# A change to a kernel

A Trainium2 kernel in raw Bass. Each change is traced through the code before it is run; then its result is given, and at the end why.

## The inputs

From the reference program:

~~~python
D_MODEL = 1024
BATCH = 1
SEQ = 512
DEPTH = 2
BLOCK_Q = 128
EPS = 1e-6
SB_HEADS = 8
SB_HEAD_DIM = 64
MLA_HEADS = 8
MLA_Q_LORA = 256
MLA_KV_LORA = 128
MLA_NOPE = 64
MLA_ROPE = 32
MLA_V = 64
ROPE_THETA = 10000.0
DSA_HEADS = 8
DSA_HEAD_DIM = 64
IDX_HEADS = 8
IDX_DIM = 32
TOPK_MAX = 256
REL_BUCKETS = 32
REL_MAX_DIST = 128
N_BRANCH = 3
BRANCH_WIDTH = 512
IN_SIZES = (SB_HEADS * SB_HEAD_DIM, SB_HEADS * SB_HEAD_DIM, SB_HEADS * SB_HEAD_DIM,
            MLA_Q_LORA, MLA_KV_LORA, MLA_ROPE,
            DSA_HEADS * DSA_HEAD_DIM, DSA_HEAD_DIM, DSA_HEAD_DIM,
            IDX_HEADS * IDX_DIM, IDX_DIM, IDX_HEADS,
            BRANCH_WIDTH, BRANCH_WIDTH, BRANCH_WIDTH,
            N_BRANCH * D_MODEL)
D_IN = sum(IN_SIZES)
kernel_name = 'hybrid_sb_mla_dsa_gated_block'
_gather_rows = jax.vmap(lambda a, i: a[i])
_drawn_inputs = setup_inputs
def setup_inputs(seed: int = 0) -> dict:
    key = jax.random.key(seed)
    ks = jax.random.split(key, 17)
    f32 = jnp.float32
    def nrm(k, shape, scale):
        return jax.random.normal(k, shape, f32) * scale
    def gain(k, shape):
        return 1.0 + 0.02 * jax.random.normal(k, shape, f32)
    x = jax.random.normal(ks[0], (BATCH, SEQ, D_MODEL), f32)
    offset = jax.random.randint(ks[1], (BATCH, 1), 0, 1024, dtype=jnp.int32)
    positions = offset + jnp.arange(SEQ, dtype=jnp.int32)[None, :]
    return {
        'x': x,
        'positions': positions,
        'norm_g': gain(ks[2], (DEPTH, D_MODEL)),
        'w_in': nrm(ks[3], (DEPTH, D_MODEL, D_IN), D_MODEL ** -0.5),
        'mla_q_norm_g': gain(ks[4], (DEPTH, MLA_Q_LORA)),
        'mla_kv_norm_g': gain(ks[5], (DEPTH, MLA_KV_LORA)),
        'mla_w_uq': nrm(ks[6], (DEPTH, MLA_Q_LORA, MLA_HEADS * (MLA_NOPE + MLA_ROPE)), MLA_Q_LORA ** -0.5),
        'mla_w_ukv': nrm(ks[7], (DEPTH, MLA_KV_LORA, MLA_HEADS * (MLA_NOPE + MLA_V)), MLA_KV_LORA ** -0.5),
        'mla_q_g': gain(ks[8], (DEPTH, MLA_NOPE + MLA_ROPE)),
        'mla_k_g': gain(ks[9], (DEPTH, MLA_NOPE + MLA_ROPE)),
        'dsa_q_g': gain(ks[10], (DEPTH, DSA_HEAD_DIM)),
        'dsa_k_g': gain(ks[11], (DEPTH, DSA_HEAD_DIM)),
        'rel_bias': nrm(ks[12], (REL_BUCKETS, DSA_HEADS), 0.5),
        'gate_b': nrm(ks[13], (DEPTH, N_BRANCH, D_MODEL), 0.02),
        'w_branch': nrm(ks[14], (DEPTH, N_BRANCH, BRANCH_WIDTH, D_MODEL), BRANCH_WIDTH ** -0.5),
        'w_out': nrm(ks[15], (DEPTH, D_MODEL, D_MODEL), D_MODEL ** -0.5),
    }
def setup_inputs(seed=0):
    import zlib
    import numpy as np
    out = dict(_drawn_inputs(seed))
    spreads = {}
    factors = {'norm_g': 3.956,
     'mla_q_norm_g': 8.0,
     'mla_kv_norm_g': 8.0,
     'mla_q_g': 8.0,
     'mla_k_g': 8.0,
     'dsa_q_g': 8.0,
     'dsa_k_g': 8.0,
     'gate_b': 8.0}
    for name, (base, spread) in spreads.items():
        noise = np.random.default_rng([zlib.crc32(name.encode()), seed]).standard_normal(out[name].shape)
        drawn = base * np.exp(spread * noise) if base else spread * noise
        out[name] = __import__('jax').numpy.asarray(drawn.astype(out[name].dtype))
    for name, factor in factors.items():
        out[name] = (out[name] * factor).astype(out[name].dtype)
    return out
~~~

## The kernel

This version passes the check below. Parts that the changes do not touch are left out, as marked.

~~~python
from contextlib import ExitStack
import math
import numpy as np
import concourse.bass as bass
from concourse import mybir
ALU = mybir.AluOpType
ACT = mybir.ActivationFunctionType
F32 = mybir.dt.float32
F32R = mybir.dt.float32r
BF16 = mybir.dt.bfloat16
I32 = mybir.dt.int32
AX_X = mybir.AxisListType.X
P = 128
D = 1024
S = 512
DEPTH = 2
KT = D // P
ST = S // P
HEADS = 8
# ... lines 20 to 29 left out
SIZES = dict(sa_q=512, sa_k=512, sa_v=512, c_q=Q_LORA, c_kv=KV_LORA, k_pe=ROPE, ds_q=512, ds_k=HD,
             ds_v=HD, ix_q=HEADS * IDX_DIM, ix_k=IDX_DIM, ix_w=HEADS, z=3 * BW, g=3 * D)
# ... lines 32 to 52 left out
def constants():
# ... lines 54 to 57 left out
    ones = np.ones((P, P))
    per_head = (r[:, None] // HD == r[None, :] // HD) * 1.0
    first_qk = (r[:, None] < QK) * np.ones((P, P))
    big_eye = eye * -MASKED
    causal = np.where(r[None, :] > r[:, None], -1.0, 0.0)
    mats = np.concatenate([eye, suffix, all_later, ones, per_head, first_qk], 1)
# ... lines 64 to 90 left out
INDEX_UNITS = [(h, t) for h in range(HEADS) for t in range(1, ST)]
N_STICK = HEADS * ST
N_SOFT = 2 * HEADS * ST
# ... lines 94 to 105 left out
STEPS = N_STICK // 2
# ... lines 107 to 124 left out
        self.sem, self.name, self.known, self.layer = sem, name, known, layer
        self.n, self.events = 0, {}
    def tick(self, *event, by=1):
        self.n += by
        self.events[self.layer.l, event] = self.n
        return self.sem, by
# ... lines 131 to 134 left out
    def at(self, *event):
        return self.of(self.layer.l, *event)
# ... lines 137 to 140 left out
def build(nc, x, positions, norm_g, w_in, q_norm_g, kv_norm_g, w_uq, w_ukv, mla_q_g, mla_k_g,
          dsa_q_g, dsa_k_g, rel_bias, gate_b, w_branch, w_out, consts, out, bias_dram, known):
    signals = {}
    layer = Layer()
    ctx = ExitStack()
    with ctx:
# ... lines 147 to 154 left out
        def place(name, shape, dt, at=None):
# ... lines 156 to 165 left out
        eye, suffix_f, all_later_f, ones, per_head, first_qk = (
# ... lines 167 to 173 left out
        cos_sin = sb("cos_sin", [P, S])
# ... lines 175 to 190 left out
        ds_k = sb("ds_k", [P, S])
        ds_v = sb("ds_v", [P, ST, HD])
        ix_w = sb("ix_w", [P, ST, HEADS])
        score = sb("score", [P, STRIPS])
        chosen_at = cursor[0]
        chosen = sb("chosen", [P, STRIPS], BF16)
        sa_q_at = cursor[0]
        sa_q = sb("sa_q", [P, 4, S])
        sa_k = sb("sa_k", [P, 4, S])
        sa_v_at = cursor[0]
        sa_v = sb("sa_v", [P, ST, BW])
        tile_bytes = S * 4
        q_head = place("q_head", [P, 2, S], F32, sa_q_at)[0]
        q_rs = place("q_rs", [P, S], F32, sa_q_at + 2 * tile_bytes)[0]
        kp_sq = place("kp_sq", [P, S], F32, sa_q_at + 3 * tile_bytes)[0]
        k_head = place("k_head", [P, K_RING, S], F32, sa_q_at + 4 * tile_bytes)[0]
        v_b = place("v_b", [P, ST, BW], F32, sa_v_at)[0]
        y_dsa = place("y_dsa", [P, 4, S], F32, sa_v_at)[0]
        lora_at = cursor[0]
        cq_hi = sb("cq_hi", [P, 2, S], F32R)
        cq_lo = sb("cq_lo", [P, 2, S], F32R)
        ckv_hi = sb("ckv_hi", [P, S], F32R)
        ckv_lo = sb("ckv_lo", [P, S], F32R)
        bias = place("bias", [P, 2, STRIPS], F32, lora_at)[0]
        norm_at = cursor[0]
        norm_sq = sb("norm_sq", [P, S])
# ... lines 217 to 223 stand in the diff
        sp_hi, at = place("sp_hi", [P, 2, STRIPS], F32R, at)
        gain_row = place("gain_row", [P, D], F32, at)[0]
        stick_a, end = place("stick_a", [P, 2, S], F32, at)
        probs, at = place("probs", [P, PR, S], F32, tmp_at)
        probs_even, at = place("probs_even", [P, STRIPS], F32, at)
        probs_odd, at = place("probs_odd", [P, ODD, S], F32, at)
        probs_dsa = place("probs_dsa", [P, DSA_RING, S], F32, sa_q_at)[0]
        ix_q_hi, at = place("ix_q_hi", [P, 2, S], F32R, tmp_at)
        ix_q_lo, at = place("ix_q_lo", [P, 2, S], F32R, at)
        ix_k, at = place("ix_k_parts", [P, S], F32R, at)
        ix_relu, at = place("ix_relu", [P, 3, S], F32, at)
        ix_k_low, at = place("ix_k_low", [2 * IDX_DIM, S], F32R, at)
        assert at <= end, at - end
        ix_q = place("ix_q_parts", [P, HEADS, S], F32R, y_at)[0]
        soft4 = place("soft4", [P, S], F32, chosen_at)[0]
        soft = [soft3[:, 0, :], soft3[:, 1, :], soft3[:, 2, :], soft4[:, :]]
        sp_lo = place("sp_lo", [P, 4 * S], F32R, y_at + 4 * S * 4)[0]
        def lo_strip(o, kt, w):
            if o == 0:
                return sp_lo[:, SOFF[kt]:SOFF[kt] + w]
            return sp_lo[:, STRIPS + SOFF[kt] - S:STRIPS + SOFF[kt] - S + w] if kt else sp_tail[:, 0:w]
        cursor[0] = end
        assert cursor[0] <= base + arena_bytes, cursor[0] - base
        br_hi, at = place("br_hi", [P, 4, S], F32R, u_at)
        br_lo, at = place("br_lo", [P, 4, S], F32R, at)
        merged, at = place("merged", [P, KT, S], F32, at)
        assert at <= sa_v_at, (at, sa_v_at)
        gate, at = place("gate", [P, 4, S], F32, sa_v_at + 4 * S * 4)
        z_sig, at = place("z_sig", [P, 2, S], F32, at)
        m_lo, at = place("m_lo", [P, KT, S], F32R, at)
# ... lines 254 to 258 left out
        pos_f, at = place("pos_f", [P, S], F32, norm_at)
        edge, at = place("edge", [P, P], F32, at)
        step_f, at = place("step_w", [P, 32], F32, at)
        prev_f, at = place("prev_w", [P, 32], F32, at)
        step_b, at = place("step_parts", [P, 3, 32], BF16, at)
# ... lines 264 to 273 left out
        bank = [ctx.enter_context(nc.psum_tensor(f"bank{i}", [P, S], F32)) for i in range(8)]
# ... lines 275 to 280 left out
        setup_dve = signal("setup_dve")
# ... lines 282 to 298 left out
        dense = signal("dense")
        act_evac = signal("act_evac")
        dve_evac = signal("dve_evac")
# ... lines 302 to 316 left out
        sp_split = signal("sp_split")
# ... lines 318 to 341 left out
        dense_tiles = (["k_pe", "ix_q0"]
                       + ["sa_q0", "sa_q1", "sa_k0", "sa_k1"] + FILL
                       + ["qh0", "qh1"] + [t for p in range(1, HEADS // 2) for t in (f"kp{p}", f"qh{2 * p}", f"qh{2 * p + 1}")])
# ... lines 345 to 351 left out
        def dbank(tile):
            if tile in ("ix_q1", "kp0"):
                return bank[2]
            if tile.startswith("kp"):
                return bank[TILE["qh0"] % 2]
            if tile.startswith("qh") and tile != "qh0":
                return bank[TILE["qh1"] % 2]
            if tile == "z0_0":
                return bank[6]
            i = TILE[tile] - FIRST_GATE
            return bank[TILE[tile] % 2] if i < 0 else bank[GATE_RING[i % 4]]
        def bank_before(tile):
# ... lines 364 to 366 left out
            if tile.startswith("qh") and tile not in ("qh0", "qh1"):
                return (f"qh{int(tile[2]) - 1}",)
            if i in (FIRST_GATE, FIRST_GATE + 1):
                return f"kp{HEADS // 2 - 1}", f"qh{HEADS - 1}"
# ... lines 371 to 416 left out
        def reach_of(e, g, ready):
# ... lines 418 to 422 left out
            e.tensor_scalar(reach_tile(g)[:, 0:w], pos_f[:, 0:w], edge[:, g:g + 1], 1.0, ALU.is_le, ALU.mult
# ... lines 424 to 436 left out
        def _(sp_eng):
            e = sp_eng
            layer.l = 0
            def pieces(name, l):
# ... lines 441 to 453 left out
                if name == "uq":
                    v = slot[:, 0:2 * 8 * P].rearrange("p (c h n) -> p c h n", c=2, h=HEADS)
                    src = w_uq[l].rearrange("(c p) (h n) -> p c h n", p=P, h=HEADS)
# ... lines 457 to 460 left out
                if name == "ukv":
                    src = w_ukv[l].rearrange("p (h n) -> p h n", h=HEADS)
                    v = slot[:, 0:HEADS * P].rearrange("p (c h n) -> p c h n", c=2, h=HEADS)
# ... lines 464 to 505 left out
            e.wait_ge(*setup_dve.at("steps_zero"))
# ... lines 507 to 517 left out
            def load_gains():
                with nc.allow_non_contiguous_dma(reason="one gain per partition, once"):
# ... lines 520 to 541 left out
            for layer.l in range(DEPTH):
# ... lines 543 to 546 left out
                e.wait_ge(*dense.at(f"qh{HEADS - 1}"))
# ... lines 548 to 562 left out
        def slab_size(name):
            if name == "small":
                return KT * SMALL
            if name == "ukv":
                return HEADS * P
            return KT * 2 * P
        def last_use(name):
# ... lines 570 to 577 left out
            if name == "uq":
                return dense, (f"qh{HEADS - 1}",)
            if name == "ukv":
                return dense, (f"kp{HEADS // 2 - 1}",)
# ... lines 582 to 611 left out
        soft_units = ([("mla", h, t) for h in range(HEADS) for t in range(ST)]
                      + [("dsa", 2 * pair + o, t) for pair in range(HEADS // 2) for t in range(ST) for o in range(2)])
# ... lines 614 to 641 left out
        def _(pe):
# ... lines 643 to 675 left out
            for layer.l in range(DEPTH):
# ... lines 677 to 681 left out
                def tile_bank(tile):
                    if tile == "ix_q1":
                        return dbank(tile)
                    if tile == "kp0":
                        pe.wait_ge(*stick_prob.at(N_STICK - 3))
                        return dbank(tile)
# ... lines 688 to 690 left out
                    return dbank(tile)
# ... lines 692 to 698 left out
                def project(tile, name, a, m, width=2 * P, part=None, rows=slice(0, S)):
                    b = dbank(tile) if part == 1 or rows.stop <= S // 2 else tile_bank(tile)
# ... lines 701 to 730 left out
                for s in range(ST):
                    mm = pe.transpose(bank[WEIGHTS][:, s * IDX_DIM:(s + 1) * IDX_DIM], norm_out[r, s * P:(s + 1) * P], eye[r, r])
# ... lines 733 to 871 left out
                uq = [w[:, SLAB_NO["uq"] % RING, 0:16 * P].rearrange("p (c h n) -> p c h n", c=2, h=HEADS) for w in (w_hi, w_lo)]
                ukv = [w[:, SLAB_NO["ukv"] % RING, 0:HEADS * P] for w in (w_hi, w_lo)]
                def values_b(s):
# ... lines 875 to 880 left out
                    three(b[:, :], [(ckv_hi[:, q], ckv_lo[:, q], ukv[0][:, HEADS * NOPE:], ukv[1][:, HEADS * NOPE:])]
                          ).then_inc(*dense.tick(f"v_b{s}"))
                def prep_q(h):
                    if h == 0:
                        use("uq")
                        pe.wait_ge(*dve_evac.at("c_q1lo"))
                    b = tile_bank(f"qh{h}")
                    three(b[:, :], [(uq[0][:, c, h, :], uq[1][:, c, h, :], cq_hi[:, c, :], cq_lo[:, c, :]) for c in range(2)]
                          ).then_inc(*dense.tick(f"qh{h}"))
# ... lines 890 to 896 left out
                def norm_q(h):
                    pe.wait_ge(*act_evac.at(f"qh{h}sq"))
                    if h >= 2:
                        pe.wait_ge(*act_evac.at(f"qh{h - 1}ln" if h % 2 else f"kp{h // 2}ln"))
                    norm(f"qh{h}", first_qk, q_sq if h else soft[0])
                def norm_k(p):
                    pe.wait_ge(*pool_work.at(f"kp{p}sq"))
                    pe.wait_ge(*act_evac.at(f"qh{2 * p - 1 if p else 0}ln"))
                    norm(f"kp{p}", per_head, kp_sq)
                def norm_tile(tile):
# ... lines 907 to 913 left out
                    pe.wait_ge(*act_evac.at(tile + "sq"))
                    if tile == "c_q0":
                        norm(tile, ones, norm_sq, True, False)
                    elif tile == "c_q1":
                        norm(tile, ones, norm_sq, False, True)
                    elif tile == "ds_k":
                        norm(tile, ones, norm_sq, k=HD)
                    else:
                        norm(tile, ones if tile == "c_kv" else per_head, norm_sq)
                for i in range(STEPS + 2):
                    if i < STEPS:
                        z_of(i)
                    if i == STEPS:
# ... lines 927 to 929 left out
                    if i == STEPS + 1:
# ... lines 931 to 935 left out
                    if 1 <= i <= STEPS:
                        suffix_of(i - 1)
                    if NORM_AT.get(i - 1) == "ds_k":
# ... lines 939 to 941 left out
                        for s in range(ST):
                            mm = pe.transpose(bank[NORM][:, s * HD:(s + 1) * HD], norm_out[r, s * P:(s + 1) * P], eye[r, r])
                        mm.then_inc(*norm_sum.tick("ds_v"))
                    if i == STEPS:
# ... lines 946 to 951 left out
                    if i == STEPS + 1:
                        values_b(1)
                        prep_q(1)
                def s_of(u):
# ... lines 956 to 968 left out
                    if br == "mla":
                        if u == 1:
                            pe.wait_ge(*dve_evac.at("kh1"))
                        if t == 0:
                            pe.wait_ge(*dve_evac.at(f"qh{h}rope"))
                            pe.wait_ge(*pool_work.at(f"kh{h}rope"))
                            pe.wait_ge(*dve_evac.at(f"kh{h}"))
                        pe.matmul(b[:, 0:w], q_head[:, h % 2, q], k_head[:, h % K_RING, 0:w], start=True, stop=True)
# ... lines 977 to 1032 left out
                for i in range(N_MLA):
# ... lines 1034 to 1037 left out
                    if h % 2 == 0 and t == 0 and h + 2 < HEADS:
                        prep_k(h // 2 + 1)
                    if t == 2 and h + 2 < HEADS:
# ... lines 1041 to 1045 left out
                    if h % 2 == 0 and t == 2 and h + 2 < HEADS:
                        norm_k(h // 2 + 1)
                    if t == 3 and h + 2 < HEADS:
# ... lines 1049 to 1051 left out
                def first_z(a, b):
                    if a == 0:
                        use("z0_0")
                        pe.wait_ge(*act_evac.at(f"qh{HEADS - 1}ln"))
                    mm = three(dbank("z0_0")[:, :], [(hslab("z0_0", k, 0, P), hslab("z0_0", k, 0, P, False),
# ... lines 1057 to 1135 left out
        def _(e):
            layer.l = 0
            def stats_of(s):
                sq, ln, rs = (stat[:, i + s:i + s + 1] for i in (0, 4, 8))
                e.wait_ge(*(x_new.before(1, s) if layer.l else x_in[s].at()))
                e.activation(x_sq[:, :], x_sb[:, s, :], ACT.Square, accum_out=sq).then_inc(*x_stat.tick("sq", s))
                e.wait_ge(*x_stat.at("sq", s))
                e.activation(ln, sq, ACT.Ln, bias=stat[:, 60:61], scale=1.0 / D).then_inc(*x_stat.tick("ln", s))
                e.wait_ge(*x_stat.at("ln", s))
                e.activation(rs, ln, ACT.Exp, scale=-0.5).then_inc(*x_stat.tick("rs", s))
# ... lines 1146 to 1158 left out
            e.wait_ge(*setup_dve.at("c0"))
# ... lines 1160 to 1169 left out
            for layer.l in range(DEPTH):
                gain = gains[:, layer.l, :]
# ... lines 1172 to 1174 left out
                e.activation(k_pe_sq[0:32, :], dbank("k_pe")[64:96, :], ACT.Square).then_inc(*act_evac.tick("k_pe low"))
                e.activation(k_pe_sq[64:96, :], dbank("k_pe")[64:96, :], ACT.Square).then_inc(*act_evac.tick("k_pe"))
                if layer.l == 0:
                    e.copy(k_rope[64:P, :], dbank("k_pe")[64:P, :]).then_inc(*act_evac.tick("k_pe raw"))
                    bias_copies(0, 2)
                hi(2)
                def copy_sa(part, j):
                    e.wait_ge(*dense.at(f"{part}{j}"))
                    dst = sa_q if part == "sa_q" else sa_k
                    e.copy(dst[:, j, :], dbank(f"{part}{j}")[:, :]).then_inc(*act_evac.tick(f"{part}{j}"))
# ... lines 1185 to 1242 left out
                    hi(6)
                for s in range(ST):
                    e.wait_ge(*dense.at("sa_v", 1, s))
                    e.copy(sa_v[:, s, :], bank[2 + s][:, :]).then_inc(*act_evac.tick("sa_v", s))
                hi(7)
                def rs_of(tile, n, dst, scale=1.0):
                    e.wait_ge(*norm_sum.at(tile))
                    e.activation(dst, bank[3 if tile == LAST_NORM else NORM][:, :], ACT.Ln, bias=stat[:, 60:61], scale=1.0 / n
                                 ).then_inc(*act_evac.tick(tile + "ln"))
                    e.wait_ge(*act_evac.at(tile + "ln"))
                    b = 0.0 if scale == 1.0 else stat[:, 61:62] if scale == HD ** -0.5 else stat[:, 62:63]
                    e.activation(dst, dst, ACT.Exp, scale=-0.5, bias=b).then_inc(*act_evac.tick(tile + "rs"))
                def sq_q(h):
                    e.wait_ge(*dense.at(f"qh{h}"))
                    if h:
                        e.wait_ge(*norm_sum.at(f"qh{h - 1}"))
                        e.wait_ge(*norm_sum.at(LAST_NORM))
                    else:
                        e.wait_ge(*sp_split.at(N_STICK - 4))
                    e.activation(q_sq[:, :] if h else soft[0], dbank(f"qh{h}")[:, :], ACT.Square
                                 ).then_inc(*act_evac.tick(f"qh{h}sq"))
                def sq_k(p):
                    e.wait_ge(*dense.at(f"kp{p}"))
                    if p:
                        e.wait_ge(*norm_sum.at(f"kp{p - 1}"))
# ... lines 1268 to 1274 stand in the diff
                        e.wait_ge(*dve_evac.at(NORMED[-2]))
                    else:
                        e.wait_ge(*dve_evac.at(f"kh{2 * p - 1}"))
                        e.wait_ge(*pool_work.at(f"kh{2 * p - 1}rope"))
                    rs_of(f"kp{p}", QK, k_rs[:, :])
                def softplus(p):
                    for u, o, pair, kt, w in stick_units(p):
                        v = soft[u % 4][:, 0:w]
                        e.wait_ge(*stick_clip.at(u))
                        e.activation(v, v, ACT.Exp).then_inc(*stick_exp.tick("exp", u))
                        e.wait_ge(*stick_exp.at("exp", u))
                        e.activation(v, v, ACT.Ln, bias=1.0).then_inc(*stick_exp.tick("ln", u))
                def rounded(p, head=None):
                    for u, o, pair, kt, w in stick_units(p):
                        if head not in (None, o):
                            continue
                        e.wait_ge(*sp_masked.at(u))
                        if kt == ST - 1 and pair:
                            e.wait_ge(*stick_sum.at(2 * p - 1))
                        e.copy(sp_hi[:, o, SOFF[kt]:SOFF[kt] + w], soft[u % 4][:, 0:w]).then_inc(*sp_rounded.tick(u))
                def stick_probs(p, head=None):
                    for u, o, pair, kt, w in stick_units(p):
                        if head not in (None, o):
                            continue
                        e.wait_ge(*stick_sum.at(u))
# ... lines 1300 to 1303 left out
                def tile_done(tile):
# ... lines 1305 to 1309 left out
                    if tile == "ds_q2":
                        e.wait_ge(*dve_evac.at("c_q1lo"))
# ... lines 1312 to 1316 left out
                    e.activation(norm_sq[r, :], dbank(tile)[r, :], ACT.Square).then_inc(*act_evac.tick(tile + "sq"))
                    if tile == "c_q0":
                        e.copy(cq_out[0][:, :], dbank(tile)[:, :]).then_inc(*act_evac.tick(tile))
# ... lines 1320 to 1322 left out
                def norm_scale(tile):
# ... lines 1324 to 1333 left out
                    rs_of(tile, n, norm_rs[:, :], HD ** -0.5 if tile.startswith("ds_q") else 1.0)
                for i in range(STEPS):
# ... lines 1336 to 1342 left out
                    if i == STEPS - 1:
# ... lines 1344 to 1352 left out
                    if NORM_AT.get(i) in EARLY and i < STEPS - 1:
# ... lines 1354 to 1361 left out
                    if i == 2:
# ... lines 1363 to 1366 left out
                        e.copy(ckv_hi[:, :], norm_out[:, :]).then_inc(*act_evac.tick("ckv_hi"))
                split_part(STEPS, 0)
                split_part(STEPS, 1)
                tile_done(LAST_NORM)
                sq_q(0)
                stick_probs(STEPS - 1)
# ... lines 1373 to 1396 left out
                for i in range(N_MLA):
# ... lines 1398 to 1402 left out
                    if h % 2 and t == 2 and h + 2 < HEADS:
# ... lines 1404 to 1410 left out
                    if h + 2 < HEADS:
# ... lines 1412 to 1441 left out
                for n in range(3):
                    for m in range(4):
# ... lines 1444 to 1447 left out
                        e.activation(z_sig[:, m % 2, :], dbank(f"z{n}_{m}")[:, :], ACT.Sigmoid).then_inc(*gate_sig.tick("z", n, m))
# ... lines 1449 to 1454 left out
                    for half in range(2):
                        for m in range(4):
# ... lines 1457 to 1461 left out
                            e.activation(gate[:, m, :], dbank(f"g{n}_{mm}")[:, :], ACT.Sigmoid,
                                         bias=gain[:, N_GAINS + g:N_GAINS + 1 + g]).then_inc(*gate_sig.tick(f"g{n}_{mm}"))
# ... lines 1464 to 1491 left out
        def _(e):
            layer.l = 0
            def xn_of(s):
                stats, mine = x_stat, dve_stat
                sq, r0, v, t, r = (stat[:, i + s:i + s + 1] for i in (0, 8, 24, 28, 12))
                e.wait_ge(*stats.at("rs", s))
                e.tensor_scalar(v, sq, 1.0 / D, EPS, ALU.mult, ALU.add).then_inc(*mine.tick("rms v", s))
                e.tensor_tensor(t, r0, r0, ALU.mult).then_inc(*mine.tick("rms t0", s))
                e.wait_ge(*mine.at("rms t0", s))
                e.tensor_tensor(t, t, v, ALU.mult).then_inc(*mine.tick("rms t1", s))
                e.wait_ge(*mine.at("rms t1", s))
                e.tensor_scalar(t, t, -0.5, 1.5, ALU.mult, ALU.add).then_inc(*mine.tick("rms t2", s))
                e.wait_ge(*mine.at("rms t2", s))
                e.tensor_tensor(r, r0, t, ALU.mult).then_inc(*mine.tick("rms r", s))
                e.wait_ge(*mine.at("rms r", s))
                e.wait_ge(*gain_row_in.at())
                e.scalar_tensor_tensor(xn[:, s, :], x_sb[:, s, :], r, gain_row[:, :], ALU.mult, ALU.mult
# ... lines 1509 to 1515 left out
            e.memset(step_f[:, :], 0.0).then_inc(*setup_dve.tick("z0"))
            e.memset(prev_f[:, :], 0.0).then_inc(*setup_dve.tick("steps_zero"))
            e.memset(k_pe_sq[:, :], 0.0).then_inc(*setup_dve.tick("k_pe zero"))
            e.memset(stat[:, 60:61], EPS).then_inc(*setup_dve.tick("c0"))
            e.memset(stat[:, 61:62], math.log(HD ** -0.5)).then_inc(*setup_dve.tick("c1"))
            e.memset(stat[:, 62:63], math.log(QK ** -0.5)).then_inc(*setup_dve.tick("c2"))
# ... lines 1522 to 1528 left out
            xn_of(SEQ[3])
            for s in SEQ[2:]:
                h_lo_of(s)
            e.wait_ge(*pos_in.at("rbp", 3))
            e.tensor_copy(pos_f[:, :], pos_i[:, :]).then_inc(*setup_dve.tick("pos"))
            e.tensor_tensor(step_f[:, :], step_f[:, :], prev_f[:, :], ALU.subtract).then_inc(*setup_dve.tick("steps"))
            e.wait_ge(*setup_dve.at("steps"))
            e.wait_ge(*consts_in.at("mats"))
            for qq in range(4):
                r = slice(32 * qq, 32 * qq + 32)
                e.tensor_scalar(edge[r, :], pos_f[r, qq:S:4], thr[r, :], None, ALU.subtract).then_inc(*setup_dve.tick("edge", qq))
            e.wait_ge(*setup_dve.at("edge", 3))
            e.wait_ge(*take_in.at())
            e.tensor_copy(take[:, :], take_f[:, 2 * P:5 * P]).then_inc(*setup_dve.tick("take"))
            e.tensor_copy(big_eye[:, :], take_f[:, 0:P]).then_inc(*setup_dve.tick("be"))
            e.tensor_copy(causal[:, :], take_f[:, P:2 * P]).then_inc(*setup_dve.tick("ca"))
            reaches(e, 0, 3)
            for layer.l in range(DEPTH):
                gain = gains[:, layer.l, :]
                def ix_q_parts(j):
                    e.wait_ge(*dense.at(f"ix_q{j}"))
                    e.tensor_copy(ix_q_hi[:, j, :], dbank(f"ix_q{j}")[:, :]).then_inc(*dve_evac.tick(f"ix_q{j}hi"))
                    e.wait_ge(*dve_evac.at(f"ix_q{j}hi"))
                    e.tensor_tensor(ix_q_lo[:, j, :], dbank(f"ix_q{j}")[:, :], ix_q_hi[:, j, :].bitcast(F32), ALU.subtract
                                    ).then_inc(*dve_evac.tick(f"ix_q{j}"))
                def first_rope_products():
# ... lines 1555 to 1560 stand in the diff
                                           ALU.mult, ALU.mult).then_inc(*dve_evac.tick("kr2"))
                    e.scalar_tensor_tensor(k_rope[rows, :], k_rope[rows, :], gain[rows, 4:5], cos_sin[rows, :],
                                           ALU.mult, ALU.mult).then_inc(*dve_evac.tick("kr0"))
                def first_rope_sums():
                    rows, low_rows = slice(64, 96), slice(96, P)
                    e.wait_ge(*dve_evac.at("kr0"))
                    e.tensor_tensor(k_rope[low_rows, :], k_rope[rows, :], turns[rows, :], ALU.add).then_inc(*dve_evac.tick("kr1"))
                    e.tensor_tensor(k_rope[rows, :], k_rope[rows, :], turns[rows, :], ALU.add).then_inc(*dve_evac.tick("kr"))
                    e.wait_ge(*dve_evac.at("kr"))
                    e.tensor_copy(k_rope[0:64, :], k_rope[64:P, :]).then_inc(*dve_evac.tick("kr low"))
                e.wait_ge(*dense.at("k_pe"))
                top, low = slice(0, IDX_DIM), slice(IDX_DIM, 2 * IDX_DIM)
                if layer.l == 0:
                    reaches(e, 3, 4)
                e.tensor_copy(ix_k_low[top, :], dbank("k_pe")[top, :]).then_inc(*dve_evac.tick("ix_k hi"))
                e.tensor_scalar(norm_out[low, :], dbank("k_pe")[low, :], HEADS ** -0.5, None, ALU.mult
                                ).then_inc(*dve_evac.tick("ix_w rows"))
                e.wait_ge(*dve_evac.at("ix_k hi"))
                if layer.l == 0:
                    e.wait_ge(*act_evac.at("k_pe raw"))
                e.tensor_tensor(ix_k_low[low, :], dbank("k_pe")[top, :], ix_k_low[top, :].bitcast(F32), ALU.subtract
                                ).then_inc(*dve_evac.tick("ix_k"))
                if layer.l == 0:
                    dve_evac.also("k_pe")
                    reaches(e, 4, 7)
                    reaches(e, 7, 8)
# ... lines 1587 to 1590 left out
                else:
                    split_lo(e, SLABS[2])
                    e.wait_ge(*act_evac.at("k_pe"))
                    b = dbank("k_pe")
                    e.scalar_tensor_tensor(k_rope[64:96, :], b[64:96, :], gain[64:96, 4:5], cos_sin[64:96, :],
                                           ALU.mult, ALU.mult).then_inc(*dve_evac.tick("kr0"))
                    e.scalar_tensor_tensor(norm_out[64:96, :], b[96:P, :], gain[96:P, 4:5], cos_sin[96:P, :],
                                           ALU.mult, ALU.mult).then_inc(*dve_evac.tick("k_pe"))
                e.wait_ge(*ix_taken.at("weights"))
                e.tensor_copy(ix_w[:, :, :], bank[WEIGHTS][:, 0:ST * IDX_DIM].rearrange("p (s n) -> p s n", s=ST)[:, :, 0:HEADS]
# ... lines 1601 to 1607 left out
                else:
# ... lines 1609 to 1619 left out
                    e.tensor_copy(sums_r[:, :], mats[:, P:3 * P]).then_inc(*setup_dve.tick("sums"))
                for u, (h, t) in enumerate(INDEX_UNITS):
# ... lines 1622 to 1633 left out
                    if layer.l and u == 16:
                        e.wait_ge(*dve_evac.at("k_pe"))
                        e.tensor_tensor(k_rope[96:P, :], k_rope[64:96, :], norm_out[64:96, :], ALU.add).then_inc(*dve_evac.tick("kr1"))
                        e.tensor_tensor(k_rope[64:96, :], k_rope[64:96, :], norm_out[64:96, :], ALU.add).then_inc(*dve_evac.tick("kr"))
# ... lines 1638 to 1640 left out
                    dst, src, wt = score[:, OFF[t]:OFF[t] + w], ix_relu[:, u % 3, 0:w], ix_w[:, t, h:h + 1]
                    e.wait_ge(*ix_relu_done.at(u))
                    if h == 0:
                        e.tensor_scalar(dst, src, wt, None, ALU.mult).then_inc(*score_sum.tick(u))
                    else:
                        e.wait_ge(*score_sum.at(u - 3))
                        e.scalar_tensor_tensor(dst, src, wt, dst, ALU.mult, ALU.add).then_inc(*score_sum.tick(u))
                if layer.l:
                    split_lo(e, SLABS[5])
                    split_lo(e, SLABS[6])
                def topk_step(n):
                    rnd, t = n // (2 * (ST - 1)), 1 + n % (ST - 1)
                    if rnd >= TOPK // 8:
                        return
                    row, best = score[:, OFF[t]:OFF[t] + P * (t + 1)], stat[:, 32 + 8 * (t - 1):40 + 8 * (t - 1)]
                    if n // (ST - 1) % 2 == 0:
                        if rnd == 0:
                            e.wait_ge(*score_masked.at(t))
                        else:
                            e.wait_ge(*topk.at("replace", rnd - 1, t))
                        e.max(best, row).then_inc(*topk.tick("max", rnd, t))
                    else:
                        e.wait_ge(*topk.at("max", rnd, t))
                        e.match_replace(row, best, row, TAKEN).then_inc(*topk.tick("replace", rnd, t))
                gain_of = {"c_kv": 0, "ds_k": 6, "c_q0": 1, "c_q1": 2}
                def normed(tile, dst, rs):
# ... lines 1667 to 1681 stand in the diff
                        e.wait_ge(*logits.at(4 * (h - K_RING) + 3))
                    r, g = (slice(0, NOPE), 4) if h % 2 == 0 else (slice(HD, P), 7)
                    e.scalar_tensor_tensor(k_head[0:NOPE, h % K_RING, :], dbank(f"kp{h // 2}")[r, :], gain[r, g:g + 1],
                                           k_rs[r, :], ALU.mult, ALU.mult).then_inc(*dve_evac.tick(f"kh{h}"))
                def clip(p):
                    for u, o, pair, kt, w in stick_units(p):
                        e.wait_ge(*stick_z.at(u))
                        if p >= 2:
                            e.wait_ge(*sp_split.at(u - 4))
                        e.tensor_scalar(soft[u % 4][:, 0:w], bank[2 + u % 4][:, 0:w], STICK_SCALE, CLIP, ALU.mult, ALU.min
                                        ).then_inc(*stick_clip.tick(u))
                def no_less(p):
                    for u, o, pair, kt, w in stick_units(p):
                        v = soft[u % 4][:, 0:w]
                        e.wait_ge(*stick_exp.at("ln", u))
                        e.scalar_tensor_tensor(v, bank[2 + u % 4][:, 0:w], STICK_SCALE, v, ALU.mult, ALU.max
                                               ).then_inc(*stick_sp.tick(u))
                def rest(p):
                    for u, o, pair, kt, w in stick_units(p):
                        e.wait_ge(*sp_rounded.at(u))
                        e.tensor_tensor(lo_strip(o, kt, w), soft[u % 4][:, 0:w],
                                        sp_hi[:, o, SOFF[kt]:SOFF[kt] + w].bitcast(F32), ALU.subtract).then_inc(*sp_split.tick(u))
                def split_part(i, part):
                    if i in SPLIT_AT:
                        split_lo(e, SPLIT_AT[i], part)
                def norm_product(tile):
                    if tile == "c_q0":
                        return
                    e.wait_ge(*act_evac.at(tile + "rs"))
                    if tile == "c_kv":
                        normed(tile, norm_out[:, :], norm_rs[:, :])
                    elif tile == "ds_k":
                        top, low, b = slice(0, HD), slice(HD, P), dbank(tile)
                        e.scalar_tensor_tensor(ds_k[top, :], b[top, :], gain[top, 6:7], norm_rs[top, :], ALU.mult, ALU.mult
                                               ).then_inc(*dve_evac.tick("ds_k even"))
                        e.scalar_tensor_tensor(ds_k[low, :], b[top, :], gain[top, 6:7], norm_rs[top, :], ALU.mult, ALU.mult
                                               ).then_inc(*dve_evac.tick("ds_k odd"))
                        e.wait_ge(*pool_work.at("ckv_lo"))
                        e.tensor_copy(norm_out[low, :], b[low, :]).then_inc(*dve_evac.tick("ds_k"))
                    elif tile == "c_q1":
                        normed("c_q0", cq_out[0][:, :], norm_rs[:, :])
                        normed("c_q1", cq_out[1][:, :], norm_rs[:, :])
                    else:
                        normed(tile, ds_q[:, int(tile[-1]), :], soft[1] if tile == LAST_NORM else norm_rs[:, :])
# ... lines 1726 to 1728 left out
                for i in range(STEPS):
                    clip(i)
                    if i == STEPS - 1:
                        norm_product(NORM_AT[i])
                    topk_step(4 * i)
                    topk_step(4 * i + 1)
                    no_less(i)
                    if i == CQ_SPLIT:
                        for c in range(2):
                            e.wait_ge(*act_evac.at(f"cq_hi{c}"))
                            e.tensor_tensor(cq_lo[:, c, :], cq_out[c][:, :], cq_hi[:, c, :].bitcast(F32), ALU.subtract
                                            ).then_inc(*dve_evac.tick(f"c_q{c}lo"))
                    if i >= 5 and i % ST == 1:
                        stick_out((i - 5) // ST)
                    split_part(i, 0)
                    if i == 0:
                        split_lo(e, SLABS[7])
                    if NORM_AT.get(i) in EARLY and i < STEPS - 1:
                        norm_product(NORM_AT[i])
                    rest(i)
                    if i in NORM_AT and NORM_AT[i] not in EARLY:
                        norm_product(NORM_AT[i])
                    split_part(i, 1)
                    if NORM_AT.get(i - 1) == "ds_k":
                        e.wait_ge(*norm_sum.at("ds_v"))
                        e.tensor_copy(ds_v[:, :, :], bank[NORM][:, 0:ST * HD].rearrange("p (s n) -> p s n", s=ST)
# ... lines 1755 to 1764 stand in the diff
                head_k(0)
                head_k(1)
                for n in range(4 * STEPS + 4, 4 * STEPS + 8):
                    topk_step(n)
                def inverse(u):
                    e.wait_ge(*probs_exp.at(u))
                    if u >= 4:
                        e.wait_ge(*probs_normed.at(u - 4))
                    e.reciprocal(stat[:, 24 + u % 4:25 + u % 4], stat[:, 20 + u % 4:21 + u % 4]).then_inc(*row_inv.tick(u))
                def turned_mla(u):
                    w = P * (soft_units[u][2] + 1)
                    e.wait_ge(*probs_turned.at(u))
                    if turned_before(u) is not None:
                        e.wait_ge(*pv_done.at("soft", turned_before(u)))
                    e.tensor_copy(turned(u), t_bank(u)[:, 0:w]).then_inc(*probs_t_ready["mla"].tick(u))
                for i in range(N_MLA):
                    br, h, t = soft_units[i]
                    w = P * (t + 1)
                    negated = stat[:, 16 + i % 4:17 + i % 4]
                    e.wait_ge(*logits.at(i))
                    if i >= 4:
                        e.wait_ge(*probs_exp.at(i - 4))
                    e.tensor_reduce(negated, s_bank(i)[:, 0:w], AX_X, ALU.max, negate=True).then_inc(*row_max.tick(i))
                    if i:
                        inverse(i - 1)
                    if i < N_MLA - ST:
                        topk_step(4 * (STEPS + 2) + i)
                    elif i < N_MLA - 1:
                        tt = i - (N_MLA - ST) + 1
                        r = slice(OFF[tt], OFF[tt] + P * (tt + 1))
                        e.wait_ge(*topk.at("replace", TOPK // 8 - 1, tt))
                        e.tensor_scalar(chosen[:, r], score[:, r], TAKEN, 1.0, ALU.is_equal, ALU.subtract
# ... lines 1797 to 1802 stand in the diff
                        head_k(h + 2)
                    if h % 2 and h + 2 < HEADS and t == 1:
                        head_k(h + 2)
                inverse(N_MLA - 1)
                for j in range(DSA_STEPS):
                    for u, o, h, t in dsa_units(j):
                        w = P * (t + 1)
                        negated, top = stat[:, 16 + u % 4:17 + u % 4], stat[:, 12 + u % 4:13 + u % 4]
                        e.wait_ge(*logits.at(u))
                        e.wait_ge(*probs_exp.at(u - 4))
                        e.wait_ge(*bias_in[o][t].at(h))
                        e.wait_ge(*probs_turned.at(u - PR))
                        e.tensor_tensor_reduce(out=probs[:, u % PR, 0:w], in0=s_bank(u)[:, 0:w],
                                               in1=bias[:, o, OFF[t]:OFF[t] + w], scale=1.0, scalar=TAKEN,
                                               op0=ALU.add, op1=ALU.max, accum_out=top).then_inc(*row_max.tick("max", u))
                        e.wait_ge(*row_max.at("max", u))
                        e.tensor_scalar(negated, top, -1.0, None, ALU.mult).then_inc(*row_max.tick(u))
                    for i in (N_MLA + 2 * j, N_MLA + 2 * j + 1):
                        if i - T_LAG < N_MLA:
                            turned_mla(i - T_LAG)
                    for u, o, h, t in dsa_units(j):
                        inverse(u)
                    if j in LO_Z:
                        split_lo(e, *LO_Z[j])
                ups = 0
                nxt = SLAB_NO["z0_0"] + 2
                for n in range(3):
                    for m in range(4):
# ... lines 1831 to 1834 left out
                        e.tensor_tensor(zs, zs, dbank(tile)[:, :], ALU.mult).then_inc(*branch.tick(tile + "z"))
# ... lines 1836 to 1840 left out
                        e.tensor_tensor(yt, yt, zs, ALU.mult).then_inc(*branch.tick(tile + "y"))
# ... lines 1842 to 1847 left out
                    for half in range(2):
                        split_lo(e, SLABS[nxt])
                        nxt += 1
                        for m in range(4 * half, 4 * half + 4):
# ... lines 1852 to 1857 left out
                            if n == 0:
                                e.tensor_tensor(merged[:, m, :], gate[:, m % 4, :], b[:, :], ALU.mult).then_inc(*merge.tick("sum", ups))
                            else:
                                g = gate[:, m % 4, :]
                                e.tensor_tensor(g, g, b[:, :], ALU.mult).then_inc(*up_gated.tick(ups))
# ... lines 1863 to 1901 left out
        def _(e):
            layer.l = 0
            hi_rows = slice(64, P)
            def angles(e):
# ... lines 1906 to 1908 left out
                e.tensor_scalar(ang[hi_rows, :], pos_f[hi_rows, :], inv_freq[hi_rows, :], 1.0, ALU.mult, ALU.mult
# ... lines 1910 to 1915 left out
                e.tensor_scalar(stat[hi_rows, 58:59], phase[hi_rows, :], 1.0 / tau, 1.0, ALU.mult, ALU.mult
# ... lines 1917 to 1919 left out
                e.tensor_scalar(turns[hi_rows, :], ang[hi_rows, :], 1.0 / tau, 1.0, ALU.mult, ALU.mult
                                ).then_inc(*angle_step.tick("t0"))
                step("t0")
                e.tensor_scalar(turns[hi_rows, :], turns[hi_rows, :], stat[hi_rows, 58:59], 1.0, ALU.add, ALU.mult
                                ).then_inc(*angle_step.tick("t1"))
                step("t1")
                e.tensor_scalar(turns[hi_rows, :], turns[hi_rows, :], magic, 1.0, ALU.add, ALU.mult).then_inc(*angle_step.tick("t2"))
                step("t2")
                e.tensor_scalar(turns[hi_rows, :], turns[hi_rows, :], magic, 1.0, ALU.subtract, ALU.mult).then_inc(*angle_step.tick("t3"))
                step("t3")
                for i, c in enumerate((c1, c2, c3)):
                    e.tensor_scalar(turned_by[hi_rows, :], turns[hi_rows, :], -c, 1.0, ALU.mult, ALU.mult
# ... lines 1932 to 1936 left out
                e.tensor_scalar(ang[hi_rows, :], ang[hi_rows, :], phase[hi_rows, :], 1.0, ALU.add, ALU.mult).then_inc(*angle_step.tick("r3"))
# ... lines 1938 to 1943 left out
            e.wait_ge(*setup_dve.at("steps"))
# ... lines 1945 to 1951 left out
            e.wait_ge(*setup_dve.at("edge", 3))
            reaches(e, 0, GROUPS, pool=True)
            angles(e)
            for layer.l in range(DEPTH):
                def lo(s):
                    split_lo(e, SLABS[s])
                n_ix = 3 * HEADS
# ... lines 1959 to 1969 left out
                for i in range(STEPS + 1):
                    if i % ST == 1:
                        mask_probs(i - 1)
                    if i < STEPS:
# ... lines 1974 to 1980 left out
                    if i == 2:
                        e.wait_ge(*act_evac.at("ckv_hi"))
                        e.tensor_tensor(ckv_lo[:, :], norm_out[:, :], ckv_hi[:, :].bitcast(F32), ALU.subtract
                                        ).then_inc(*pool_work.tick("ckv_lo"))
                def rope_k(h):
                    r = slice(0, 64) if h % 2 == 0 else slice(64, P)
                    e.wait_ge(*act_evac.at(f"kp{h // 2}rs"))
                    if h >= K_RING:
                        e.wait_ge(*logits.at(4 * (h - K_RING) + 3))
                    e.tensor_tensor(k_head[64:P, h % K_RING, :], k_rope[r, :], k_rs[r, :], ALU.mult
                                    ).then_inc(*pool_work.tick(f"kh{h}rope"))
                    e.wait_ge(*pool_work.at(f"kh{h}rope"))
                def squares_k(p):
                    e.wait_ge(*act_evac.at(f"kp{p}sq"))
                    e.tensor_tensor(kp_sq[:, :], kp_sq[:, :], k_pe_sq[:, :], ALU.add).then_inc(*pool_work.tick(f"kp{p}sq"))
                    e.wait_ge(*pool_work.at(f"kp{p}sq"))
# ... lines 1997 to 2000 left out
                for i in range(N_SOFT + 1):
                    if i:
# ... lines 2003 to 2005 left out
                        e.tensor_scalar(probs[:, u % PR, 0:w], probs[:, u % PR, 0:w], stat[:, 24 + u % 4:25 + u % 4], 1.0,
                                        ALU.mult, ALU.mult).then_inc(*probs_normed.tick(u))
                    if i < N_SOFT:
                        br, h, t = soft_units[i]
                        if br == "mla" and h + 2 < HEADS and h % 2 == 0 and t == 0:
# ... lines 2011 to 2013 left out
                        if br == "mla" and h + 2 < HEADS and t == (1 if h % 2 else 3):
# ... lines 2015 to 2023 left out
def program(nc, arrays, known):
    args = [nc.dram_tensor(n, a.shape, mybir.dt.from_np(a.dtype), kind="ExternalInput").ap() for n, a in arrays.items()]
    out = nc.dram_tensor("out_dram", (1, S, D), F32, kind="ExternalOutput").ap()
    bias_dram = nc.dram_tensor("bias_dram", (HEADS, S, S), F32).ap()
# ... lines 2028 to 2038 left out
~~~

## The check

Each version is built for the chip and then run in the instruction-level simulator with its race detector on. The run must end, and the outputs must be finite and agree with the reference within bounds. A version can fail by a data race, a semaphore race, a deadlock, NaN or inf, wrong values, a read of memory that it has not written, or a refusal by the build. The simulator fills memory that was never written with NaN and refuses most reads of bytes that still belong to an earlier tile. The race detector takes semaphore waits and drains, with what follows from them, as order. Queue order serves between TensorE's matmuls and transposes, except in the row-tile case below; on another engine it does not order a compute instruction's write after an earlier compute instruction's read, whatever the distance. It also counts as data races, when nothing orders them, two engines on one PSUM bank and 32-partition quadrant, reads included; two matmuls from different row tiles of one tiling mode into one bank and quadrant; and two Pool instructions in which different Q7 cores both read or both write the same 16 partitions, the cores being counted from each operand's start partition. A wait on an engine's compute instruction covers its earlier compute instructions. Most reads of SBUF or PSUM bytes last written under another tensor's name are refused, padding included.

## Change 1, to the kernel above

~~~diff
--- before.py
+++ after.py
@@ -217,7 +217,7 @@
         norm_rs = sb("norm_rs", [P, S])
         norm_out = sb("norm_out", [P, S])
         cq_out = [norm_out, norm_sq]
-        q_sq, k_rs = norm_sq, norm_rs
+        q_sq, k_rs, q_turn = norm_sq, norm_rs, norm_out
         LAST_NORM = FILL[-1]
         tmp_at = cursor[0]
         soft3, at = place("soft", [P, 3, S], F32, tmp_at)
@@ -1268,7 +1268,7 @@
                     e.activation(kp_sq[:, :], dbank(f"kp{p}")[:, :], ACT.Square).then_inc(*act_evac.tick(f"kp{p}sq"))
                 def rs_q(h):
                     if h:
-                        e.wait_ge(*dve_evac.at(f"qh{h - 1}"))
+                        e.wait_ge(*dve_evac.at(f"qh{h - 1}rope"))
                     rs_of(f"qh{h}", QK, q_rs[:, :], QK ** -0.5)
                 def rs_k(p):
                     if p == 0:
@@ -1555,6 +1555,7 @@
                     rows, low_rows = slice(64, 96), slice(96, P)
                     e.wait_ge(*cos_done.at("sin"))
                     e.wait_ge(*gains_in.at("b", DEPTH - 1, 2))
+                    e.memset(cos_sin[0:64, :], 1.0).then_inc(*setup_dve.tick("cs ones"))
                     e.tensor_scalar(cos_sin[64:P, :], ang[64:P, :], sign[64:P, :], None, ALU.mult).then_inc(*setup_dve.tick("cs"))
                     e.wait_ge(*setup_dve.at("cs"))
                     e.scalar_tensor_tensor(turns[rows, :], k_rope[low_rows, :], gain[low_rows, 4:5], cos_sin[low_rows, :],
@@ -1667,15 +1668,19 @@
                     g = gain_of.get(tile, 5)
                     src = dst if tile == "c_q0" else dbank(tile)[:, :]
                     e.scalar_tensor_tensor(dst, src, gain[:, g:g + 1], rs, ALU.mult, ALU.mult).then_inc(*dve_evac.tick(tile))
-                def head_q(h):
-                    e.wait_ge(*act_evac.at(f"qh{h}rs"))
+                def turn_q(h):
+                    e.wait_ge(*dense.at(f"qh{h}"))
+                    if h == 0:
+                        e.wait_ge(*dve_evac.at("q_turn"))
                     if h >= 2:
                         e.wait_ge(*logits.at(4 * (h - 2) + 3))
-                    e.scalar_tensor_tensor(q_head[:, h % 2, :], dbank(f"qh{h}")[:, :], gain[:, 3:4], q_rs[:, :],
-                                           ALU.mult, ALU.mult).then_inc(*dve_evac.tick(f"qh{h}"))
+                    e.tensor_tensor(q_head[:, h % 2, :], dbank(f"qh{h}")[:, :], q_turn[:, :], ALU.mult
+                                    ).then_inc(*dve_evac.tick(f"qh{h}"))
+                def head_q(h):
                     e.wait_ge(*dve_evac.at(f"qh{h}"))
-                    qr = q_head[64:P, h % 2, :]
-                    e.tensor_tensor(qr, qr, cos_sin[64:P, :], ALU.mult).then_inc(*dve_evac.tick(f"qh{h}rope"))
+                    e.wait_ge(*act_evac.at(f"qh{h}rs"))
+                    e.tensor_tensor(q_head[:, h % 2, :], q_head[:, h % 2, :], q_rs[:, :], ALU.mult
+                                    ).then_inc(*dve_evac.tick(f"qh{h}rope"))
                 def head_k(h):
                     e.wait_ge(*act_evac.at(f"kp{h // 2}rs"))
                     if h >= K_RING:
@@ -1755,10 +1760,17 @@
                                       ).then_inc(*dve_evac.tick("ds_v"))
                     topk_step(4 * i + 2)
                     topk_step(4 * i + 3)
+                if layer.l == 0:
+                    e.wait_ge(*setup_dve.at("cs ones"))
+                    e.wait_ge(*setup_dve.at("cs"))
+                e.wait_ge(*dve_evac.at("c_q1lo"))
+                e.tensor_scalar(q_turn[:, :], cos_sin[:, :], gain[:, 3:4], None, ALU.mult).then_inc(*dve_evac.tick("q_turn"))
                 split_part(STEPS, 0)
                 split_part(STEPS, 1)
                 for n in range(4 * STEPS, 4 * STEPS + 4):
                     topk_step(n)
+                    if n == 4 * STEPS + 1:
+                        turn_q(0)
                 head_q(0)
                 stick_out(3)
                 norm_product(LAST_NORM)
@@ -1797,6 +1809,10 @@
                                         ).then_inc(*topk.tick("chosen", tt))
                     if i >= T_LAG:
                         turned_mla(i - T_LAG)
+                    if i == 0:
+                        turn_q(1)
+                    if t == ST - 1 and h + 2 < HEADS:
+                        turn_q(h + 2)
                     if h + 1 < HEADS and t == (0 if h else 1):
                         head_q(h + 1)
                     if h % 2 == 0 and h + 2 < HEADS and t == 3:
~~~

### Trace

1. The hunks, in order.
 a. `q_sq, k_rs, q_turn = norm_sq, norm_rs, norm_out`: a new name for `norm_out`, [128, 512] fp32, 2048 bytes per partition. No space is added.
 b. `rs_q(h)` on ScalarE now waits for `dve_evac` `qh{h-1}rope` in place of `qh{h-1}`.
 c. `memset` of `cos_sin[0:64, :]` to 1.0, ticking `setup_dve` `cs ones`.
 d. `head_q` is split. `turn_q` does PSUM bank × `q_turn` into `q_head` and ticks `qh{h}`. `head_q` multiplies all of `q_head` by `q_rs` and ticks `qh{h}rope`.
 e. After the STEPS loop, waits and `q_turn = cos_sin * gain[:, 3:4]`. `turn_q(0)` goes inside the second topk loop.
 f. In the MLA loop, `turn_q(1)` at i = 0 and `turn_q(h + 2)` at t = 3.

2. Arithmetic first. The old value on rows 0:64 is bank × gain × q_rs, and on rows 64:128 it is further multiplied by `cos_sin`. The new value is bank × (cos_sin × gain) × q_rs, with cos_sin = 1 on rows 0:64. Only the rounding differs, so values agree.

3. Who owns `norm_out` when `q_turn` is written? It is also `cq_out[0]`. The cq_lo subtraction reads `cq_out[c]` after `e.wait_ge(*act_evac.at(f"cq_hi{c}"))`, so the ScalarE event is covered through DVE. The new `e.wait_ge(*dve_evac.at("c_q1lo"))` covers the last DVE read, since c = 1 follows c = 0. Pool's read for `ckv_lo` is covered by `e.wait_ge(*pool_work.at("ckv_lo"))` in the ds_k branch. The PE transposes of its low rows are covered by the wait for `norm_sum` `ds_v`. Every prior reader shown is closed.

4. Is `q_turn` overwritten while in use? Its last reader is `turn_q(7)`, at h = 5, t = 3, i = 23. `head_q(7)` waits `dve_evac` `qh7` before anything of the next layer, which orders layer 1's DVE writes to `norm_out`. The overlay `m_lo` begins at `norm_at` (8192 + 8192 + 4096 bytes past `sa_v_at`) and holds gate-stage data, later than that. This one closes on the `qh7` wait.

5. `cos_sin` rows 0:64 are written under their own name. In layer 0 both `cs ones` and `cs` are waited for before `q_turn` reads them, and layer 1 is later in the same DVE stream. Whether another tensor overlays those rows lies in omitted lines. Operands are legal: `turn_q` has one PSUM input and one SBUF input, all starting at partition 0, writing fp32 to SBUF.

6. `rs_q(h)` overwrites `q_rs`. Its reader is now the `head_q` multiply, which ticks `qh{h-1}rope`, and that is what the new wait names. `head_q(h)` still waits for `qh{h}rs`. Both directions are ordered.

7. The destination `q_head` lies over the first two tiles of `sa_q`. Could `turn_q(0)` overwrite it while the PE still reads `sa_q`? It waits for `dense` `qh0`, a PE event; `prep_q(0)` needs c_q1lo, and its call site is in omitted lines. For h ≥ 2 the wait `logits.at(4 * (h - 2) + 3)` guards the earlier head's slot, as before. No fault is established here.

8. What did the old `head_q` wait bring along? `act_evac.at(f"qh{h}rs")` follows `qh{h}ln`, which follows `norm_sum` `qh{h}`; the PE's `norm_q(h)` waits `act_evac` `qh{h}sq`. So the old bank read came after ScalarE's Square, which reads the same bank:
`e.activation(q_sq[:, :] if h else soft[0], dbank(f"qh{h}")[:, :], ACT.Square`.
The new bank read, in `turn_q`, waits only for `dense` `qh{h}`, its own `q_turn`, and logits when h ≥ 2.

9. Take h = 0. ScalarE runs `split_part(STEPS, 0)`, `split_part(STEPS, 1)`, `tile_done(LAST_NORM)`, `sq_q(0)`. `sq_q(0)` waits `dense` `qh0` and `sp_split.at(N_STICK - 4)`. With N_STICK = 32 that is unit 28, produced by `rest(14)` inside DVE's STEPS loop, before `turn_q(0)`. DVE runs q_turn, two split parts, topk steps n = 64 and 65, then `turn_q(0)`, which waits `dense` `qh0`. Both engines are released by the same matmul.

10. Does something on DVE imply `qh0sq`? The topk steps wait on DVE's own `topk` events. The split parts can depend at most on ScalarE's matching high halves, which precede `sq_q(0)` in its queue. The `qh0rs` wait comes only afterwards, in `head_q(0)`.

11. Does something on ScalarE imply that `turn_q(0)` is over before the Square? The printed waits of `sq_q(0)` name no `dve_evac` `qh0`. `rs_q(h)` waits on DVE come after squares, and none exists for h = 0. Neither direction is closed.

12. Both accesses cover `dbank("qh0")[:, :]`: all 128 partitions, so all four quadrants of one bank, 512 columns. The Trainium skill's PSUM page says a ScalarE read against a VectorE read in one bank and quadrant raises PSUM_COLLISION, with wrong data. The check counts it as a race too, reads included.

13. h = 1 has the same shape: `turn_q(1)` at i = 0 has DVE past `logits.at(0)`, and whether the PE issued `norm_q(1)` before that is in omitted lines. For h = 2, logits 3 orders the Square only if its matmul was issued behind `norm_q(2)`, also omitted. Head 0 does not depend on these.

14. Bank reuse: could `qh{h}` now release a bank before the Square has read it? `norm_q`, at t = 3 by the visible pattern, waits for `qh{h}sq` on the PE itself before the next `prep_q`, though the call lines are omitted. Deadlock: `turn_q(h + 2)` at t = 3 needs a projection whose bank was freed by `turn_q(h + 1)` four trips earlier, so no cycle shows.

15. Weighing: arithmetic, aliasing and operand rules hold on the printed lines. The unordered pair of ScalarE Square and VectorE multiply on the `qh0` bank exists on every schedule, in layer 0 already. The forecast is a data race on a PSUM bank.

Verdict before the run: it fails with a data race (chance of passing: 4 in 100).

### Result

The version failed with a data race.

~~~text
PsumBankConflict: PSUM bank conflict (core 0): DVE READ(bank0) and the earlier Activation READ(bank0) both use PSUM bank 0, partitions 0-31, and nothing orders them: the earlier instruction is Activation instruction #267 and engine DVE is only synchronized with Activation instructions through #265.
Prior Instruction I-8696 : ACT Activation wait:S[sp_split]>=29 out=[dt.float32@soft_90_set:[[1536, 128], [1, 512]]] in=[dt.float32@bank0_set:[[512, 128], [1, 512]], 0, 1, 0] func=ActivationFunctionType.Square  update:S[act_evac]++1
Current Instruction I-11310 : DVE TensorTensor wait:S[dve_evac]>=27 out=[dt.float32@q_head_76_set:[[1024, 128], [1, 512]]] in=[dt.float32@bank0_set:[[512, 128], [1, 512]], dt.float32@norm_out_89_set:[[512, 128], [1, 512]]] op=AluOpType.mult  update:S[dve_evac]++1
~~~

## Trying a fix

Steps 8 to 12 found this fault. The prior instruction is the Square of `sq_q(0)` (wait on `sp_split`), Activation #267, against DVE's known #265. The current one is `turn_q(0)` reading bank0 through `dbank("qh0")` with `norm_out`. A wait for `qh{h}sq` in `turn_q` orders every head.

~~~diff
--- before.py
+++ after.py
@@ -1671,4 +1671,5 @@
                 def turn_q(h):
                     e.wait_ge(*dense.at(f"qh{h}"))
+                    e.wait_ge(*act_evac.at(f"qh{h}sq"))
                     if h == 0:
                         e.wait_ge(*dve_evac.at("q_turn"))
~~~

The Square completes before any `turn_q` reads its bank, and the tick `qh{h}` again implies both reads are over, so bank reuse is covered too. For head 0, `sq_q(0)` needs nothing later from DVE. The new risk is a deadlock: the left-out call sites of `sq_q(1)` and later heads could stand behind a row maximum that DVE issues after `turn_q`. Their squares likely come earlier, since `head_q` soon needs the roots. Chance of passing: 79 in 100.

The patched version passed the check.

The pass confirms that waiting for `qh{h}sq` orders the two reads and that no deadlock follows, which the forecast could only call likely from left-out call sites; the patched version was not run on a chip. The patch cures the fault for every head. It gives up only the multiply's freedom to run before or beside the Square, and that missing order was the fault; the multiply still precedes the `qh{h}rs` wait. The `dense` wait left in `turn_q` is now redundant.

## Why change 1 failed

The deciding rule, from the check, is that two engines on one bank and quadrant must be ordered, reads included. The Trainium skill's PSUM page reports that ScalarE-read against VectorE-read raises `PSUM_COLLISION` with wrong data, so a chip is harmed whenever the two overlap in time. Before the change the bank read stood in `head_q`, behind `e.wait_ge(*act_evac.at(f"qh{h}rs"))`, an event that follows the Square on ScalarE.

The trace in hindsight. Steps 8 to 12 decided it, and they hold.

Step 14 miscounts: "freed by `turn_q(h + 1)` four trips earlier" fails for h = 0, where `turn_q(2)` stands at i = 3 and `turn_q(1)` at i = 0, three trips earlier. The absence of a cycle is unaffected. The "second topk loop" of step 1e is the loop over `range(4 * STEPS, 4 * STEPS + 4)`, the first of the two printed after the STEPS loop; step 9 has its place right.

Step 10 rested on `split_lo`, whose body is left out; the message bears it out. Steps 7, 13 and 14 lean on omitted PE lines. The pass settles for the check, in the patched version, the doubts on `sa_q`, bank reuse and heads 1 and up, the last through a wait written for every h.

To carry over. When a PSUM access is moved ahead of a wait on another engine, check whether that wait also ordered it behind that engine's own accesses, reads included, to the same bank and quadrant; a wait on the producing matmul does not order two readers.
